# A change to a kernel

A Trainium2 kernel in raw Bass. Each change is traced through the code before it is run; then its result is given, and at the end why.

## The inputs

From the reference program:

~~~python
D_MODEL = 1024
BATCH = 1
SEQ = 512
DEPTH = 2
DEC_BATCH = 8
DEC_SEQ = 16
PAST_LEN = 256
CHUNK = 64
Q_BLOCK = 128
N_A = DEPTH // 2
N_B = DEPTH - N_A
SB_HEADS = 16
SB_HEAD_DIM = D_MODEL // SB_HEADS
SB_WIDTH = SB_HEADS * SB_HEAD_DIM
DA_HEADS = 8
DA_HEAD_DIM = D_MODEL // (2 * DA_HEADS)
DA_V_DIM = 2 * DA_HEAD_DIM
DA_WIDTH = DA_HEADS * DA_V_DIM
DA_QK_WIDTH = DA_HEADS * 2 * DA_HEAD_DIM
ROT_DIM = DA_HEAD_DIM // 4
ROPE_THETA = 500000.0
NORM_EPS = 1e-6
MASK_VALUE = -1e30
kernel_name = "yoco_stickbreak_diffattn_stream_step"
_drawn_inputs = setup_inputs
def setup_inputs(seed: int = 0) -> dict:
    key = jax.random.key(seed)
    ks = jax.random.split(key, 32)
    f32 = jnp.float32
    D = D_MODEL
    sd = D ** -0.5
    def nrm(k, shape, s=1.0):
        return jax.random.normal(k, shape, f32) * s
    def gain(k, shape):
        return 1.0 + 0.05 * jax.random.normal(k, shape, f32)
    return {
        "x_prompt": nrm(ks[0], (BATCH, SEQ, D)),
        "x_sample": nrm(ks[1], (DEC_BATCH, DEC_SEQ, D)),
        "c_prompt": nrm(ks[2], (BATCH, D)),
        "c_sample": nrm(ks[3], (DEC_BATCH, D)),
        "cache_a_k": nrm(ks[4], (N_A, DEC_BATCH, PAST_LEN, SB_HEADS, SB_HEAD_DIM)),
        "cache_a_v": nrm(ks[5], (N_A, DEC_BATCH, PAST_LEN, SB_HEADS, SB_HEAD_DIM)),
        "cache_b_k": nrm(ks[6], (DEC_BATCH, PAST_LEN, DA_HEADS, 2, DA_HEAD_DIM)),
        "cache_b_v": nrm(ks[7], (DEC_BATCH, PAST_LEN, DA_HEADS, DA_V_DIM)),
        "ln_pre_a": gain(ks[8], (N_A, D)),
        "ln_post_a": gain(ks[9], (N_A, D)),
        "mod_w_a": nrm(ks[10], (N_A, D, 3 * D), sd),
        "mod_b_a": nrm(ks[11], (N_A, 3 * D), 0.02),
        "w_in_a": nrm(ks[12], (N_A, D, 4 * SB_WIDTH), sd),
        "w_out_a": nrm(ks[13], (N_A, SB_WIDTH, D), SB_WIDTH ** -0.5),
        "ln_kv": gain(ks[14], (D,)),
        "mod_w_kv": nrm(ks[15], (D, 2 * D), sd),
        "mod_b_kv": nrm(ks[16], (2 * D,), 0.02),
        "w_kv_b": nrm(ks[17], (D, DA_QK_WIDTH + DA_WIDTH), sd),
        "ln_pre_b": gain(ks[18], (N_B, D)),
        "ln_post_b": gain(ks[19], (N_B, D)),
        "mod_w_b": nrm(ks[20], (N_B, D, 3 * D), sd),
        "mod_b_b": nrm(ks[21], (N_B, 3 * D), 0.02),
        "w_in_b": nrm(ks[22], (N_B, D, DA_QK_WIDTH + DA_WIDTH), sd),
        "w_out_b": nrm(ks[23], (N_B, DA_WIDTH, D), DA_WIDTH ** -0.5),
        "lambda_q1": nrm(ks[24], (N_B, DA_HEAD_DIM), 0.1),
        "lambda_k1": nrm(ks[25], (N_B, DA_HEAD_DIM), 0.1),
        "lambda_q2": nrm(ks[26], (N_B, DA_HEAD_DIM), 0.1),
        "lambda_k2": nrm(ks[27], (N_B, DA_HEAD_DIM), 0.1),
        "subln_b": gain(ks[28], (N_B, DA_V_DIM)),
    }
def setup_inputs(seed=0):
    import zlib
    import numpy as np
    out = dict(_drawn_inputs(seed))
    spreads = {}
    factors = {'mod_b_kv': 2.701, 'lambda_q1': 5.746, 'lambda_k1': 8.0}
    for name, (base, spread) in spreads.items():
        noise = np.random.default_rng([zlib.crc32(name.encode()), seed]).standard_normal(out[name].shape)
        drawn = base * np.exp(spread * noise) if base else spread * noise
        out[name] = __import__('jax').numpy.asarray(drawn.astype(out[name].dtype))
    for name, factor in factors.items():
        out[name] = (out[name] * factor).astype(out[name].dtype)
    return out
~~~

## The kernel

This version passes the check below. Parts that the changes do not touch are left out, as marked.

~~~python
import math
from contextlib import ExitStack
import numpy as np
import concourse.bass as bass
from concourse import mybir
from concourse.alu_op_type import AluOpType as ALU
F32 = mybir.dt.float32
BF16 = mybir.dt.bfloat16
F32R = mybir.dt.float32r
ACT = mybir.ActivationFunctionType
AX = mybir.AxisListType
P = 128
D = 1024
KT = D // P
SEQ = 512
NT = SEQ // P
NSEQ = 8
NEW = 16
TT = NT + 1
TOK = TT * P
PAST = 256
PK = PAST // P
KEYS = PAST + NEW
PAIRS = 8
HD = 64
NC = 512
ROWS = 1 + NSEQ
SCALE = HD ** -0.5
EPS = 1e-6
# ... lines 30 to 33 left out
HEAD = 8
# ... lines 35 to 65 left out
def build(nc, i, o):
    ctx = ExitStack()
    with ctx:
        def sb(name, shape, dt=F32):
            return ctx.enter_context(nc.sbuf_tensor(name, shape, dt))
        def sem(name):
            return ctx.enter_context(nc.semaphore(name))
# ... lines 73 to 78 left out
        X, RA, RB, RC, RD, KN = (region(20) for _ in range(6))
# ... lines 80 to 86 left out
        def cut(r, a, /, **dims):
            names = " ".join(dims)
            return sub(r, a, math.prod(dims.values())).rearrange(f"p ({names}) -> p {names}", **dims)
        hhl = sb("h_parts", [P, 2, KT, TOK], F32R)
        whl = sb("w_parts", [P, 2, 2, 2 * NC], F32R)
        hhi, hlo = hhl[:, 0], hhl[:, 1]
# ... lines 93 to 97 left out
        const = sb("const", [P, C_N])
        ident = const[:, C_ID:C_ID + P]
        maskf = cut(WR, 12, n=3 * P + NEW)
        maskb = sb("maskb", [P, 2 * P + NEW + P], BF16)
        mask_sb, mask_da = maskb[:, 0:P], maskb[:, P:2 * P]
        mask_new, identb = maskb[:, 2 * P:2 * P + NEW], maskb[:, 2 * P + NEW:]
        lnT = sb("lnT", [P, 3, KT])
        biasT = sb("biasT", [P, 6, KT])
        ss = sb("ss", [P, 2 * TT])
        rstd = sb("rstd", [P, 2 * TT])
        small = sb("small", [P, 64])
        ysq = sb("ysq", [P, 2, TT])
# ... lines 110 to 115 stand in the diff
        lamv = cut(RH, 1.5, a=4, d=HD)
        gvec = [[sub(X, 8 * l + 4 * b, D) for b in range(2)] for l in range(2)]
        def msum(m):
            return sub(RH, 3, NC) if m % 2 == 0 else sub(RC, 16, NC) if m < 4 else sub(X, 16, NC)
        xh, h32a = tok(KN), feat(RB)
        kT, qT, gT, v, knat, qnat = feat(RA), feat(RB), feat(RC), tok(RD), tok(KN), tok(RC)
        xh2, hkv32, hb32 = tok(RC), feat(RD), feat(RB)
        kbT, qbT, vb, kbn, qbn, obuf = feat(RA), feat(RB), tok(RD), tok(KN), tok(X), tok(X)
        ysb = tok(KN)
        junk = [sub(RH, 2 * b, NC) for b in range(2)]
        qz = cut(WR, 8, b=2, h=2, n=NC)
        AT = cut(KN, 0, h=2, j=NT, q=NC)
# ... lines 128 to 132 left out
        vnew = [sub(KN, 16, D), sub(RD, 16, D)]
        ktc = [cut(X, 8.5 * b, k=PAIRS, n=KEYS) for b in range(2)]
        qb = cut(X, 17, k=PAIRS, n=32)
        sbeta, sstay, sex = (cut(WR, 8 + 2.25 * b, g=2, n=KEYS) for b in range(3))
        sAT = cut(RH, 0, g=2, k=3, n=P)
        kcb = [cut(WR, 0, k=PK, n=D), cut(RD, 0, k=PK, n=D)]
        vcb = [kbT[:, 4 * b:4 * b + 4, 0:SEQ].rearrange("p (k c) n -> p k c n", c=2) for b in range(2)]
        vnewb = [qbT[:, 2 * b:2 * b + 2, 0:SEQ] for b in range(2)]
        ktcb = [cut(KN, 8.5 * b, k=PAIRS, n=KEYS) for b in range(2)]
        qbb = cut(KN, 17, k=PAIRS, n=32)
        WTW = P + NEW
# ... lines 144 to 150 stand in the diff
            "av": i["cache_a_v"].rearrange("a s (k p) h d -> (a s) p k (h d)", p=P),
            "bk": i["cache_b_k"].rearrange("s (k p) h c d -> s p k (h c d)", p=P),
            "bv": i["cache_b_v"].rearrange("s (k p) h d -> s p k (h d)", p=P),
        }
        out_p = {
# ... lines 156 to 175 left out
        chunks = [("ak", wa, 2), ("ak", wa, 3), ("av", wa, 4), ("av", wa, 5), ("aq", wa, 0), ("aq", wa, 1),
# ... lines 177 to 179 left out
        SL = 4
        A0, YA, B0, YB = 0, 6, 8, 14
        dst_of = {"ak": knat, "av": v, "aq": qnat, "bk": kbn, "bv": vb, "bq": qbn}
        freed, count = {}, {"act": 0, "dve": 0}
        for ci, (kind, _, _) in enumerate(chunks):
# ... lines 185 to 203 left out
        s_const, s_mask, s_x, s_c, s_vec = sem("const_in"), sem("mask_in"), sem("x_in"), sem("c_in"), sem("vectors_in")
        s_maskb, s_silu_c, s_cz, s_lam, s_lamx, s_sub = (sem(n) for n in (
            "masks_cast", "silu_c", "c_zeroed", "lambda_dots", "lambda_exp", "subln_scaled"))
        s_gb, s_first = sem("gate_vectors_in"), [sem(f"first_in{n}") for n in range(4)]
        s_w, s_mw = [sem(f"weights_in{b}") for b in range(2)], [sem(f"mod_weights_in{b}") for b in range(2)]
        s_whi, s_wlo, s_wu = sem("w_high"), sem("w_low"), sem("w_slot_used")
        s_mu, s_macc, s_msum, s_mout, s_mdone = (sem(n) for n in (
            "mod_slot_used", "mod_first_summed", "mod_partial_read", "mod_out", "mod_read"))
        s_dve = sem("dve_chain")
        s_ss, s_var, s_sqrt, s_rstd, s_xh, s_xhA = (sem(n) for n in (
            "squares_summed", "variance", "sqrt_done", "rstd_ready", "normed_dve", "normed_act"))
# ... lines 215 to 221 stand in the diff
            "y_variance", "y_sqrt", "x_updated", "x_back", "x_spilled"))
        s_gact, s_gate = sem("gate_silu"), sem("gated")
        s_zero = sem("zeroed")
        s_gw = [[sem(f"g_weights_in{l}{b}") for b in range(2)] for l in "ab"]
        s_ghi, s_glo, s_g, s_gr = ([sem(f"g_{n}_{l}") for l in "ab"] for n in ("w_high", "w_low", "projected", "read"))
        a_qz, a_vst, a_z, a_sig, a_ex, a_mul, a_t, a_at, a_av, a_or = (sem("a_" + n) for n in (
            "q_staged", "v_staged", "z_ready", "sigmoids", "scanned", "a_ready", "t_ready", "at_ready", "o_ready", "o_read"))
        c_kt, c_krA, c_krV, c_q, c_z, c_sig, c_ex, c_mul, c_t, c_at, c_av, c_or = (sem("c_" + n) for n in (
            "k_transposed", "k_read_act", "k_read_dve", "q_staged", "z_ready", "sigmoids", "scanned",
            "a_ready", "t_ready", "at_ready", "o_ready", "o_read"))
        c_k, c_v, c_vn = ([sem(f"c_{n}_in{b}") for b in range(2)] for n in ("k", "v", "vnew"))
        b_qz, b_s, b_mx, b_nb, b_p, b_rc, b_c1, b_w, b_t, b_wt, b_o, b_or = (sem("b_" + n) for n in (
            "q_staged", "s_ready", "max", "neg_max", "p_ready", "reciprocal", "coefficient", "w_ready", "t_ready",
            "wt_ready", "o_ready", "o_read"))
        (d_kt, d_krA, d_krV, d_q, d_s, d_mx, d_nb, d_p, d_rc, d_rs, d_cm, d_wt, d_wtr, d_o, d_or) = (
            sem("d_" + n) for n in ("k_transposed", "k_read_act", "k_read_dve", "q_staged", "s_ready",
                                    "max", "neg_max", "p_ready", "reciprocal", "row_scale", "combiner", "wt_ready",
                                    "wt_read", "o_ready", "o_read"))
        d_k, d_v, d_vn, d_out = ([sem(f"d_{n}{b}") for b in range(2)] for n in ("k_in", "v_in", "vnew_in", "o_out"))
        s_osq, s_oss, s_ov, s_osr, s_og, s_oin, s_out = (sem(n) for n in (
            "o_squares", "o_sums", "o_var", "o_sqrt", "o_scaled", "o_sample_in", "y_stored"))
        def wait_slot_used(eng, n):
            ci, s = divmod(n, SL)
            if s == SL - 1:
                eng.wait_ge(s_pj, TT * (ci + 1))
            else:
                eng.wait_ge(s_wu, (SL - 1) * ci + s + 1)
        def wait_read(eng, ci, t):
            for e, v_ in freed[ci, t]:
                eng.wait_ge({"act": s_pjA, "dve": s_pjV}[e], v_)
        def wait_chunk_read(eng, ci):
            for t in (TT - 2, TT - 1):
                wait_read(eng, ci, t)
        ALL = [("s", 0), ("s", 1)] + [("p", k) for k in range(KT)]
# ... lines 256 to 260 left out
        tr_of, uses = {}, []
        for st, groups, banks in STAGES:
# ... lines 263 to 271 left out
        def wait_tr_read(eng, n):
            for e in uses[n][0]:
                eng.wait_ge({"act": s_trA, "dve": s_trV}[e], tr_done(n, e))
        def wait_group_read(eng, st, grp):
            wait_tr_read(eng, next(n for n, g in tr_of[st] if g == grp))
        def wait_stage_read(eng, st):
            n = tr_of[st][-1][0]
            for e, s_ in (("act", s_trA), ("dve", s_trV)):
                if tr_done(n, e):
                    eng.wait_ge(s_, tr_done(n, e))
        def tr_dst(dst, grp):
            kind, k = grp
            return dst[:, k, 0:SEQ] if kind == "p" else dst[:, 4 * k:4 * k + 4, SEQ:TOK]
        def tr_bank(n, grp):
            b = ps[uses[n][1]]
            return b[:, :] if grp[0] == "p" else b[:, :].rearrange("p (a n) -> p a n", a=4)
        beside = {}
        for k, idx in ((0, 5), (0, 6), (1, 7), (1, 8), (2, 9)):
            beside.setdefault((A0, k), []).append(("xa", idx))
            beside.setdefault((B0, k), []).append(("xb", idx))
        for idx in range(len(ALL)):
            beside.setdefault((A0 + 2, idx + 1) if idx < 7 else (A0 + 3, idx - 6), []).append(("ka", idx))
            beside.setdefault((YB - 2, idx // 2), []).append(("kb", idx))
        for idx in range(len(HALVES[0])):
            beside.setdefault((YA - 1, idx + 1), []).append(("q1a", idx))
            beside.setdefault((YB - 1, idx + 3), []).append(("q1b", idx))
        H_BASE = {"xa": 0, "ya": KT, "kv": 2 * KT, "b": 3 * KT, "yb": 4 * KT}
        h_src = {"xa": h32a, "ya": feat(RB), "kv": hkv32, "b": hb32, "yb": gT}
        def split_ready(eng, name, k):
            if name in ("xa", "kv"):
                st = "xa" if name == "xa" else "xb"
                wait_group_read(eng, st, ("p", k))
                wait_group_read(eng, st, ("s", k // 4))
            elif name == "ya":
                eng.wait_ge(s_gate, k + 1)
            elif name == "b":
# ... lines 308 to 314 stand in the diff
        def beside_slot(n):
            return [g for k in (2 * (n % SL), 2 * (n % SL) + 1) for g in beside.get((n // SL, k), []) if g[0] in tr_out]
        block = ctx.enter_context(nc.Block())
        @block.sync
        def _(sp):
# ... lines 320 to 327 left out
            sp.dma_start(subs[:, :], i["subln_b"].rearrange("a (n b) -> (a n) b", b=1)).then_inc(s_vec, 16)
# ... lines 329 to 332 left out
            def load(n):
                ci, s = divmod(n, SL)
                if n >= 2:
                    sp.wait_ge(s_wlo, n - 1)
# ... lines 337 to 342 left out
            for l, (bias, ln) in enumerate(((i["mod_b_a"], i["ln_post_a"]), (i["mod_b_b"], i["ln_post_b"]))):
                sp.dma_start(gvec[l][0], bias[0, 2 * D:3 * D].partition_broadcast(P)).then_inc(s_gb, 16)
# ... lines 345 to 444 left out
        def _(pool):
# ... lines 446 to 478 left out
            with pool.Fori(0, PAIRS // 2) as it:
                for b in range(2):
# ... lines 481 to 483 left out
                    nc.gpsimd.tensor_copy(vst[:, b], v[:, 0:NT, bass.ts(p, P)]).then_inc(a_vst, 1)
# ... lines 485 to 499 left out
            with pool.Fori(0, PAIRS // 2) as it:
                for b in range(2):
                    stage_q(it * 2 + b, b, qbT, b_qz, b_s, NT)
            pool.wait_ge(b_or, HEAD + NT * PAIRS)
            zero(qbb)
            zero(swT[:, :, P:WTW])
            with pool.Fori(0, NSEQ // 2) as it:
                for b in range(2):
# ... lines 508 to 514 stand in the diff
            nc.scalar.activation(cT[:, :, 0:ROWS], cin, ACT.Silu).then_inc(s_silu_c, 1)
            act.wait_ge(s_lam, 1)
            nc.scalar.activation(small[:, 2:4], small[:, 0:2], ACT.Exp).then_inc(s_lamx, 1)
            def square_sums(stage, dst, ready):
                for t in range(TT):
                    ready(t)
                    nc.scalar.activation(dst[:, t, :], x[:, t, :], ACT.Square,
                                         accum_out=ss[:, TT * stage + t:TT * stage + t + 1]).then_inc(s_ss, 1)
                act.wait_ge(s_var, stage + 1)
                nc.scalar.activation(ss[:, TT * stage:TT * (stage + 1)], ss[:, TT * stage:TT * (stage + 1)],
                                     ACT.Sqrt).then_inc(s_sqrt, 1)
                act.wait_ge(s_rstd, stage + 1)
                for t in NORM_ACT:
                    nc.scalar.activation(dst[:, t, :], x[:, t, :], ACT.Copy, scale=rstd[:, TT * stage + t:TT * stage + t + 1])\
                        .then_inc(s_xhA, 1)
            def w_high(n):
                if n >= SL * len(chunks):
                    return
                act.wait_ge(s_w[n % 2], 16 * (n // 2 + 1))
                if n >= 2:
                    wait_slot_used(act, n - 2)
# ... lines 536 to 542 stand in the diff
                    for e, v_ in freed[ci, t]:
                        if e != "act":
                            continue
                        act.wait_ge(s_pj, TT * ci + t + 1)
                        if kind[0] == "y":
                            act.wait_ge(s_pjA, v_ - 1)
                            nc.scalar.activation(junk[t % 2], ps[t][:, :], ACT.Square,
                                                 accum_out=ysq[:, c, t:t + 1]).then_inc(s_pjA, 1)
                        else:
                            nc.scalar.activation(dst_of[kind][:, t, NC * (c % 2):NC * (c % 2 + 1)], ps[t][:, :],
                                                 ACT.Copy).then_inc(s_pjA, 1)
            def read_group(stage, idx, dst):
                n, grp = tr_of[stage][idx]
                if "act" in uses[n][0]:
                    act.wait_ge(s_tr, n + 1)
                    nc.scalar.activation(tr_dst(dst, grp), tr_bank(n, grp), ACT.Copy).then_inc(s_trA, 1)
            def stream(c0, c1, split=1):
                for n in range(SL * c0, SL * c1):
                    if SL * c0 + split <= n + 1 < SL * c1:
                        w_high(n + 1)
                    for stage, idx in beside_slot(n):
                        read_group(stage, idx, tr_out[stage])
                    if n % SL == SL - 1:
                        read(n // SL)
                    if n // SL == 11:
                        for k in range(2 * (n % SL), 2 * (n % SL) + 2):
                            h_high("b", k)
# ... lines 570 to 577 left out
            def modulate(stage, name, dst, vs):
                for idx, (n, (kind, k)) in enumerate(tr_of[stage]):
                    if "act" in uses[n][0]:
                        act.wait_ge(s_tr, n + 1)
# ... lines 582 to 685 left out
            def exps(p, u):
# ... lines 687 to 689 left out
                for c in range(2):
                    nc.scalar.activation(pr[:, u % 2, c, 0:w], ps[2 * (u % 2) + c][:, 0:w], ACT.Exp,
                                         bias=small[:, 16 + 4 * u + c:17 + 4 * u + c], scale=SCALE,
                                         accum_out=small[:, 32 + 4 * u + c:33 + 4 * u + c]).then_inc(b_p, 1)
            def read_wt(p, u):
# ... lines 695 to 697 left out
                nc.scalar.activation(wT[:, u % 2, 0:w], ps[4 + u % 2][:, 0:w], ACT.Copy).then_inc(b_wt, 1)
            def read_o(p, u):
                act.wait_ge(b_o, p * NT + (HEAD + u + 1))
                nc.scalar.activation(obuf[:, NT - 1 - u, bass.ts(p, P)], ps[6][:, 0:P], ACT.Copy,
                                     scale=small[:, 34 + 4 * u:35 + 4 * u]).then_inc(b_or, 1)
# ... lines 703 to 719 left out
            with act.Fori(0, PAIRS // 2 - 1) as it:
                for b in range(2):
                    pair_b(it * 2 + b, b, True)
            pair_b(PAIRS - 2, 0, True)
            pair_b(PAIRS - 1, 1, False)
            def exps_s(s):
                for g in range(2):
                    act.wait_ge(d_nb, s * 2 + (HEAD + g + 1))
# ... lines 728 to 734 stand in the diff
                act.wait_ge(d_o, s + HEAD)
                nc.scalar.activation(swT[:, 0:2, 0:P], ps[4][:, 0:2 * P].rearrange("p (k n) -> p k n", k=2), ACT.Copy)
# ... lines 737 to 742 stand in the diff
            act.wait_ge(b_or, HEAD + NT * PAIRS)
            act.wait_ge(b_w, HEAD + NT * PAIRS)
            read_k(ktcb, d_kt, d_krA, 0, 0)
# ... lines 746 to 772 stand in the diff
            chain = [0]
            def link(ins):
                chain[0] += 1
# ... lines 776 to 782 stand in the diff
                a, b = TT * stage, TT * (stage + 1)
                dve.wait_ge(s_ss, b)
                nc.vector.tensor_scalar(ss[:, a:b], ss[:, a:b], 1.0 / D, EPS, ALU.mult, ALU.add).then_inc(s_var, 1)
                dve.wait_ge(s_sqrt, stage + 1)
                nc.vector.reciprocal(rstd[:, a:b], ss[:, a:b]).then_inc(s_rstd, 1)
                dve.wait_ge(s_rstd, stage + 1)
                for t in NORM_DVE:
                    nc.vector.tensor_scalar(dst[:, t, :], x[:, t, :], rstd[:, a + t:a + t + 1], None, ALU.mult)\
# ... lines 791 to 799 left out
            def finish_task(n):
# ... lines 801 to 803 left out
                if c < 4:
# ... lines 805 to 809 left out
                    if vi % 2 == 0:
                        nc.vector.tensor_tensor(dst, src, bias, ALU.add).then_inc(s_mdone, 1)
                    else:
# ... lines 813 to 815 left out
                        nc.vector.tensor_tensor(dst, dst, ln, ALU.mult).then_inc(s_mdone, 1)
                else:
                    layer = 0 if group == "a" else 1
                    half = slice(NC * (c - 4), NC * (c - 3))
                    dve.wait_ge(s_gb, 64)
                    dst = G[layer][:, r, half]
                    link(nc.vector.tensor_tensor(dst, ps[7][:, :], gvec[layer][0][:, half], ALU.add))
                    nc.vector.tensor_tensor(dst, dst, gvec[layer][1][:, half], ALU.mult).then_inc(s_mdone, 1)
            def w_low(n):
                if n >= SL * len(chunks):
                    return
                dve.wait_ge(s_whi, n + 1)
                nc.vector.tensor_tensor(whl[:, n % 2, 1, :], wraw[n % 2], whl[:, n % 2, 0, :].bitcast(F32), ALU.subtract)\
# ... lines 829 to 835 stand in the diff
                for t in range(TT):
                    for e, v_ in freed[ci, t]:
                        if e != "dve":
                            continue
                        dve.wait_ge(s_pj, TT * ci + t + 1)
# ... lines 841 to 845 left out
                        if kind[0] == "y":
                            gate = G[int(ci >= YB)][:, int(t == NT), NC * c:NC * (c + 1)]
                            nc.vector.tensor_tensor(dst, ps[t][:, :], gate, ALU.mult).then_inc(s_pjV, 1)
                        else:
                            nc.vector.tensor_copy(dst, ps[t][:, :]).then_inc(s_pjV, 1)
            def read_group(stage, idx, dst):
                n, grp = tr_of[stage][idx]
                if "dve" in uses[n][0]:
                    dve.wait_ge(s_tr, n + 1)
                    nc.vector.tensor_copy(tr_dst(dst, grp), tr_bank(n, grp)).then_inc(s_trV, 1)
            def stream(c0, c1, split=1):
                for n in range(SL * c0, SL * c1):
                    ci, s = divmod(n, SL)
                    if SL * c0 + split <= n + 1 < SL * c1:
                        w_low(n + 1)
                    if n == SL * (YB - 1):
                        wait_chunk_read(dve, YB - 2)
                        rotate(qbn, gate0, 0, PAIRS)
                    for stage, idx in beside_slot(n):
                        read_group(stage, idx, tr_out[stage])
                    todo = tasks_of(ci - 1) if ci < YA else []
                    if s < len(todo):
                        finish_task(todo[s])
                    if s == SL - 1:
                        if ci < YA:
                            read_partial(4 + ci)
                        read(ci)
                    if ci == 11:
                        h_low("b", 2 * s)
                        h_low("b", 2 * s + 1)
                    if n == SL * 10 - 1:
                        wait_chunk_read(dve, 9)
                        rotate(kbn, gate0, 0, 2 * PAIRS)
# ... lines 879 to 1068 left out
            def combine(p, u):
                w = P * (NT - u)
                l, r, c1 = 32 + 4 * u, 34 + 4 * u, 48 + u
                dve.wait_ge(b_p, p * (2 * NT) + (HEAD + 2 * u + 2))
                dve.wait_ge(b_or, p * NT + (HEAD + u + 1 - NT))
                nc.vector.reciprocal(small[:, r:r + 2], small[:, l:l + 2]).then_inc(b_rc, 1)
                dve.wait_ge(b_rc, p * NT + (HEAD + u + 1))
                nc.vector.scalar_tensor_tensor(small[:, c1:c1 + 1], small[:, l:l + 1], small[:, r + 1:r + 2], neglam[:, :],
                                               ALU.mult, ALU.mult).then_inc(b_c1, 1)
                dve.wait_ge(b_c1, p * NT + (HEAD + u + 1))
                nc.vector.scalar_tensor_tensor(pr[:, u % 2, 0, 0:w], pr[:, u % 2, 1, 0:w], small[:, c1:c1 + 1],
                                               pr[:, u % 2, 0, 0:w], ALU.mult, ALU.add).then_inc(b_w, 1)
# ... lines 1081 to 1097 left out
            def soft_s(s):
                for g in range(2):
                    dve.wait_ge(d_s, s * 2 + (HEAD + g + 1))
                    nc.vector.tensor_reduce(small[:, 16 + g:17 + g], ps[2 + g][:, 0:KEYS], AX.X, ALU.max).then_inc(d_mx, 1)
                    dve.wait_ge(d_mx, s * 2 + (HEAD + g + 1))
                    nc.vector.tensor_scalar(small[:, 18 + g:19 + g], small[:, 16 + g:17 + g], -SCALE, None, ALU.mult)\
                        .then_inc(d_nb, 1)
                for g in range(2):
                    dve.wait_ge(d_p, s * 2 + (HEAD + g + 1))
                    nc.vector.reciprocal(small[:, 22 + g:23 + g], small[:, 20 + g:21 + g]).then_inc(d_rc, 1)
                    dve.wait_ge(d_rc, s * 2 + (HEAD + g + 1))
                    nc.vector.tensor_tensor(small[:, 24 + g:25 + g], small[:, 22 + g:23 + g], sgn[:, :], ALU.mult).then_inc(d_rs, 1)
# ... lines 1110 to 1115 stand in the diff
            with dve.Fori(0, NSEQ // 2 - 1) as it:
# ... lines 1117 to 1145 stand in the diff
            for s in (a_z, a_t, a_av, c_kt, c_z, c_t, c_av, b_s, b_t, b_o, d_kt, d_s, d_wt, d_o, *s_g):
                pe.sem_inc(s, HEAD)
            mm, tp = nc.tensor.matmul, nc.tensor.transpose
            def parts(out, a, w, start, stop):
                (ah, al), (wh, wl) = a, w
                mm(out, ah, wh, start=start, stop=False)
                mm(out, ah, wl, start=False, stop=False)
                return mm(out, al, wh, start=False, stop=stop)
            def second(n):
# ... lines 1155 to 1160 left out
                if c < 4:
                    for f in range(4):
                        last = mm(bank[:, ROWS * f:ROWS * (f + 1)], m[rows, P * f:P * (f + 1)],
                                  const[rows, C_SEL:C_SEL + ROWS], start=True, stop=True)
                else:
                    c0 = (C_EXP, C_EXS)[r]
                    last = mm(bank[:, :], const[rows, c0:c0 + P], m[rows], start=True, stop=True)
                last.then_inc(s_mout, 1)
            def first_mod(n):
# ... lines 1170 to 1172 left out
                for kk in range(2):
                    for j in range(4):
                        last = mm(ps[n % 2][32 * j:32 * j + 32, :], cT[:, 4 * kk + j, :], first[n][:, 4 * kk + j, :],
                                  start=kk == 0, stop=kk == 1)
                last.then_inc(s_macc, 1)
            def side_mods(ci, s):
# ... lines 1179 to 1181 left out
                for b in range(2):
                    pe.wait_ge(s_mw[b], 16 * (n + 1))
                    for kk in range(2):
                        j = 2 * b + kk
                        last = mm(ps[5][32 * j:32 * j + 32, :], cT[:, 2 * s + kk, :], mraw[b][:, kk, :],
                                  start=s == 0, stop=s == SL - 1, skip_group_check=True)
                last.then_inc(s_mu, 1)
            def turn(stage, idx):
                src = tr_src[stage]
                n, (kind, k) = tr_of[stage][idx]
                same = [m for m in range(n) if uses[m][1] == uses[n][1]]
                if same:
                    wait_tr_read(pe, same[-1])
                for b in range(4):
                    t, f = (b, k) if kind == "p" else (NT, 4 * k + b)
                    if stage in ("xa", "xb"):
                        ready, mine = (s_xh, NORM_DVE) if t in NORM_DVE else (s_xhA, NORM_ACT)
                        pe.wait_ge(ready, len(mine) * int(stage == "xb") + mine.index(t) + 1)
                    last = tp(ps[uses[n][1]][:, P * b:P * (b + 1)], src[:, t, P * f:P * (f + 1)], ident)
                last.then_inc(s_tr, 1)
            tr_src = {"xa": xh, "ka": knat, "q1a": qnat, "q2a": qnat, "xb": xh2, "kb": kbn, "q1b": qbn, "q2b": qbn, "og": obuf}
# ... lines 1203 to 1227 stand in the diff
                        side_mods(ci, s)
                    todo = tasks_of(ci - 1) if ci < YA else []
                    if s < len(todo):
                        if todo[s] == 4:
                            wait_stage_read(pe, "xa")
# ... lines 1233 to 1244 left out
            def gate(l, p, b, n):
                half, kq = divmod(n, 4)
                if n == 0:
                    pe.wait_ge(s_glo[l], p + (HEAD + 1))
                if kq == 0:
                    pe.wait_ge(s_gr[l], p * 2 + (HEAD + half))
                w = [whl[:, b, a, :].rearrange("p (k n) -> p k n", k=KT) for a in range(2)]
                for k in (2 * kq, 2 * kq + 1):
                    tt = slice(320 * half, 320 * (half + 1))
                    last = parts(ps[7][:, 0:320], (w[0][:, k, :], w[1][:, k, :]), (hhi[:, k, tt], hlo[:, k, tt]),
                                 k == 0, k == KT - 1)
                if kq == 3:
                    last.then_inc(s_g[l], 1)
# ... lines 1258 to 1270 left out
            def turn_a(p, u):
# ... lines 1272 to 1274 left out
                for j in range(q + 1):
                    last = tp(ps[4 + u % 2][:, P * j:P * (j + 1)], beta[:, u % 4, P * j:P * (j + 1)], ident)
                last.then_inc(a_t, 1)
            def values_a(p, b):
# ... lines 1279 to 1281 left out
                for j in range(NT):
                    for h in range(2):
                        last = mm(ps[6][HD * h:HD * (h + 1), P * j:SEQ], vst[:, b, j, HD * h:HD * (h + 1)],
# ... lines 1285 to 1307 left out
            def turn_k(kcs, k_in, ready, done, s, b):
                pe.wait_ge(k_in[b], (s - b) * 8 + 16)
                for c in range(4):
                    pe.wait_ge(done[c % 2], s * 2 + (HEAD + c // 2))
                    for a in range(2):
                        for k in range(PK):
                            last = tp(ps[c % 2][:, PAST * a + P * k:PAST * a + P * (k + 1)],
                                      kcs[b][:, k, P * (2 * c + a):P * (2 * c + a + 1)], ident)
                    last.then_inc(ready, 1)
            def scores_s(s, ktcs, b, q, k_read, staged, ready, free, add_mask):
# ... lines 1318 to 1320 left out
                for g in range(2):
                    pe.wait_ge(free, s * 2 + (HEAD + g - 1))
                    for j in range(4):
                        last = mm(ps[2 + g][32 * j:32 * j + 32, 0:KEYS], q[:, 4 * g + j, :], ktcs[b][:, 4 * g + j, :],
                                  start=True, stop=True, skip_group_check=True)
                    if add_mask:
                        last = mm(ps[2 + g][:, PAST:KEYS], identb, mask_new, start=False, stop=True, skip_group_check=True)
                    last.then_inc(ready, 1)
            def sample_a(s, b, more):
                if more:
                    turn_k(kc, c_k, c_kt, (c_krA, c_krV), s + 1, 1 - b)
                for g in range(2):
                    pe.wait_ge(c_mul, s * 2 + (HEAD + g + 1))
                    pe.wait_ge(c_at, s * 2 + (HEAD + g - 1))
                    for k in range(3):
                        w = P if k < 2 else NEW
                        last = tp(ps[4 + g][0:w, P * k:P * (k + 1)], sbeta[:, g, P * k:P * k + w], ident)
# ... lines 1338 to 1342 left out
                for g in range(2):
                    pe.wait_ge(c_at, s * 2 + (HEAD + g + 1))
                    pe.wait_ge(c_or, s * 2 + (HEAD + g - 1))
                    for a in range(4):
# ... lines 1347 to 1350 left out
                        last = mm(out, vnew[b][0:NEW, pair], sAT[0:NEW, g, 2, :], start=False, stop=True)
# ... lines 1352 to 1373 left out
            def scores_b(p, b, u):
# ... lines 1375 to 1379 left out
                for c in range(2):
                    mm(ps[2 * (u % 2) + c][:, 0:w], qz[:, b, c, P * q:P * (q + 1)], kbT[:, p, 0:w], start=True, stop=True)
                    last = mm(ps[2 * (u % 2) + c][:, P * q:w], identb, mask_da, start=False, stop=True, skip_group_check=True)
                last.then_inc(b_s, 1)
            def turn_b(p, u):
                pe.wait_ge(b_w, p * NT + (HEAD + u + 1))
                pe.wait_ge(b_wt, p * NT + (HEAD + u - 1))
                for j in range(NT - u):
                    last = tp(ps[4 + u % 2][:, P * j:P * (j + 1)], pr[:, u % 2, 0, P * j:P * (j + 1)], ident)
                last.then_inc(b_t, 1)
            def values_b(p, u):
                pe.wait_ge(b_wt, p * NT + (HEAD + u + 1))
                pe.wait_ge(b_or, p * NT + (HEAD + u))
                for j in range(NT - u):
                    last = mm(ps[6][:, 0:P], wT[:, u % 2, P * j:P * (j + 1)], vb[:, j, bass.ts(p, P)],
# ... lines 1395 to 1419 left out
            def sample_b(s, b, more):
                if more:
                    turn_k(kcb, d_k, d_kt, (d_krA, d_krV), s + 1, 1 - b)
                pe.wait_ge(d_cm, s * 2 + (HEAD + 2))
                pe.wait_ge(d_wtr, s + HEAD)
                for k in range(3):
                    w = P if k < 2 else NEW
                    for g in range(2):
                        last = mm(ps[4][0:w, P * k:P * (k + 1)], spr[:, g, P * k:P * k + w], cmat[:, g, :],
                                  start=g == 0, stop=g == 1)
                last.then_inc(d_wt, 1)
                if more:
                    scores_s(s + 1, ktcb, 1 - b, qbb, (d_krA, d_krV), d_q, d_s, d_p, False)
                pe.wait_ge(d_v[b], (s - b) * 16 + 32)
                pe.wait_ge(d_vn[b], (s - b) * 8 + 16)
                pe.wait_ge(d_wtr, s + (HEAD + 1))
                pe.wait_ge(d_or, s + HEAD)
                for g in range(2):
                    for k in range(3):
                        w = P if k < 2 else NEW
                        for j in range(4):
                            hh = 4 * g + j
                            v_ = vcb[b][:, k, g, P * j:P * (j + 1)] if k < 2 else vnewb[b][0:NEW, g, P * j:P * (j + 1)]
                            last = mm(ps[5][32 * j:32 * j + 32, P * g:P * (g + 1)], swT[0:w, k, NEW * hh:NEW * hh + 32], v_,
                                      start=k == 0, stop=k == 2, skip_group_check=True)
                last.then_inc(d_o, 1)
            pe.wait_ge(s_zero, 11)
            pe.wait_ge(b_or, HEAD + NT * PAIRS)
            turn_k(kcb, d_k, d_kt, (d_krA, d_krV), 0, 0)
            scores_s(0, ktcb, 0, qbb, (d_krA, d_krV), d_q, d_s, d_p, False)
            with pe.Fori(0, NSEQ // 2 - 1) as it:
                for b in range(2):
                    sample_b(it * 2 + b, b, True)
            sample_b(NSEQ - 2, 0, True)
# ... lines 1454 to 1461 stand in the diff
_OUTS = [("y_p", (1, SEQ, D)), ("y_s", (NSEQ, NEW, D)), ("ak_p", (1, 1, SEQ, 16, HD)), ("av_p", (1, 1, SEQ, 16, HD)),
         ("bk_p", (1, SEQ, 8, 2, HD)), ("bv_p", (1, SEQ, 8, P)), ("ak_s", (1, NSEQ, NEW, 16, HD)),
         ("av_s", (1, NSEQ, NEW, 16, HD)), ("bk_s", (NSEQ, NEW, 8, 2, HD)), ("bv_s", (NSEQ, NEW, 8, P))]
def kernel(**inputs):
    import concourse.bacc as _bacc
    from concourse.bass_utils import run_bass_kernel_spmd as _run
    a = {k: np.ascontiguousarray(x) for k, x in inputs.items()}
    def columns(rows):
        return np.ascontiguousarray(rows.reshape(-1, KT, P).transpose(2, 0, 1))
# ... lines 1471 to 1481 left out
    ins = {n: nc.dram_tensor(f"in_{n}", x.shape, F32, kind="ExternalInput").ap() for n, x in arrays.items()}
    outs = {n: nc.dram_tensor(f"out_{n}", shape, F32, kind="ExternalOutput").ap() for n, shape in _OUTS}
    ins["x_scratch"] = nc.dram_tensor("x_scratch", (P, TT, D), F32, kind="Internal").ap()
    ins["o_scratch"] = nc.dram_tensor("o_scratch", (NSEQ, NEW, 2, 4, P), F32, kind="Internal").ap()
# ... lines 1486 to 1488 left out
~~~

## The check

Each version is built for the chip and then run in the instruction-level simulator with its race detector on. The run must end, and the outputs must be finite and agree with the reference within bounds. A version can fail by a data race, a semaphore race, a deadlock, NaN or inf, wrong values, a read of memory that it has not written, or a refusal by the build. The simulator fills memory that was never written with NaN and refuses most reads of bytes that still belong to an earlier tile. The race detector takes semaphore waits and drains, with what follows from them, as order. Queue order serves between TensorE's matmuls and transposes, except in the row-tile case below; on another engine it does not order a compute instruction's write after an earlier compute instruction's read, whatever the distance. It also counts as data races, when nothing orders them, two engines on one PSUM bank and 32-partition quadrant, reads included; two matmuls from different row tiles of one tiling mode into one bank and quadrant; and two Pool instructions in which different Q7 cores both read or both write the same 16 partitions, the cores being counted from each operand's start partition. A wait on an engine's compute instruction covers its earlier compute instructions. Most reads of SBUF or PSUM bytes last written under another tensor's name are refused, padding included.

## Change 1, to the kernel above

~~~diff
--- before.py
+++ after.py
@@ -110,6 +110,7 @@
         yvar = sb("yvar", [P, 3, TT])
         neglam = sb("neglam", [P, 1])
         sgn = sb("sgn", [P, 1])
+        osum = sb("osum", [P, TT * PAIRS])
         subs = sb("subs", [P, 1])
         first = [cut(r, 0, k=KT, n=NC) for r in (RA, RB, RC, RD)]
         cT, cin = cut(RH, 0, k=KT, r=32), cut(RH, 1, k=KT, r=ROWS)
@@ -144,7 +145,7 @@
         swT = cut(KN, 18, k=3, n=WTW)
         gate0 = G[0][:, :, :].rearrange("p a n -> p (a n)")
         spr, cmat, osb = cut(gate0, 0, g=2, n=KEYS), cut(gate0, 3, g=2, n=P), cut(gate0, 4, b=2, n=2 * P)
-        sq = cut(gate0, 0, b=2, n=D)
+        osq = qbT[:, 4:6, 0:SEQ]
         ps = [ctx.enter_context(nc.psum_tensor(f"bank{b}", [P, NC], F32)) for b in range(8)]
         caches = {
             "ak": i["cache_a_k"].rearrange("a s (k p) h d -> (a s) p k (h d)", p=P),
@@ -215,7 +216,7 @@
         NORM_DVE, NORM_ACT = (4, 0, 2), (1, 3)
         s_tr, s_trA, s_trV = sem("transposed"), sem("transposed_read_act"), sem("transposed_read_dve")
         s_pj, s_pjA, s_pjV = sem("projected"), sem("projected_read_act"), sem("projected_read_dve")
-        s_hhi, s_hlo = sem("h_high"), sem("h_low")
+        s_hhi, s_hlo, s_hhs, s_hls = sem("h_high"), sem("h_low"), sem("h_high_samples"), sem("h_low_samples")
         s_stored = {n: sem("stored_" + n) for n in ("ak", "av", "bk", "bv")}
         s_rot = sem("rotated")
         s_yv, s_ysr, s_x2, s_xr, s_xs = (sem(n) for n in (
@@ -308,7 +309,8 @@
                 wait_slot_used(eng, SL * 11 + k // 2)
             else:
                 wait_group_read(eng, "og", ("p", k))
-                wait_group_read(eng, "og", ("s", k // 4))
+        def h_columns(name):
+            return slice(0, SEQ if name == "yb" else TOK)
         def split_behind(idx):
             return {2: 0, 3: 1, 4: 2, 5: 3, 7: 4, 8: 5, 9: 6}.get(idx)
         tr_out = {"ka": kT, "q1a": qT, "kb": kbT, "q1b": qbT}
@@ -508,7 +510,7 @@
                     stage_new(it * 2 + b, b, kbT, qbT, ktcb, qbb, d_q, d_s)
         @block.scalar
         def _(act):
-            for s in (a_sig, a_at, c_sig, c_krA, c_at, b_p, b_wt, b_or, d_p, d_krA, d_wtr, d_or, *d_out, *s_ghi, *s_gr):
+            for s in (a_sig, a_at, c_sig, c_krA, c_at, b_p, b_wt, b_or, d_p, d_krA, d_wtr, d_or, s_osq, *d_out, *s_ghi, *s_gr):
                 act.sem_inc(s, HEAD)
             act.wait_ge(s_c, 16)
             act.wait_ge(s_cz, 1)
@@ -536,7 +538,8 @@
                 nc.scalar.activation(whl[:, n % 2, 0, :], wraw[n % 2], ACT.Copy).then_inc(s_whi, 1)
             def h_high(name, k):
                 split_ready(act, name, k)
-                nc.scalar.activation(hhi[:, k, :], h_src[name][:, k, :], ACT.Copy).then_inc(s_hhi, 1)
+                n = h_columns(name)
+                nc.scalar.activation(hhi[:, k, n], h_src[name][:, k, n], ACT.Copy).then_inc(s_hhi, 1)
             def read(ci):
                 kind, c = chunks[ci][0], chunks[ci][2]
                 for t in range(TT):
@@ -728,7 +731,10 @@
                     act.wait_ge(d_wt, s + HEAD)
                     nc.scalar.activation(spr[:, g, :], ps[2 + g][:, 0:KEYS], ACT.Exp, bias=small[:, 18 + g:19 + g],
                                          scale=SCALE, accum_out=small[:, 20 + g:21 + g]).then_inc(d_p, 1)
-            def sample_b(s, b, more):
+            def squares(t):
+                act.wait_ge(s_oss, t + HEAD)
+                nc.scalar.activation(osq, obuf[:, t, :].rearrange("p (c n) -> p c n", c=2), ACT.Square).then_inc(s_osq, 1)
+            def sample_b(s, b, more, tile=None):
                 if more:
                     read_k(ktcb, d_kt, d_krA, s + 1, 1 - b)
                 act.wait_ge(d_wt, s + (HEAD + 1))
@@ -737,6 +743,8 @@
                 nc.scalar.activation(swT[0:NEW, 2, 0:P], ps[4][0:NEW, 2 * P:3 * P], ACT.Copy).then_inc(d_wtr, 1)
                 if more:
                     exps_s(s + 1)
+                if tile is not None:
+                    squares(tile)
                 act.wait_ge(d_o, s + (HEAD + 1))
                 act.wait_ge(d_out[b], (s - b) * 32 + HEAD)
                 nc.scalar.activation(osb[:, b], ps[5][:, 0:2 * P], ACT.Copy).then_inc(d_or, 1)
@@ -746,27 +754,30 @@
             exps_s(0)
             with act.Fori(0, NSEQ // 2 - 1) as it:
                 for b in range(2):
-                    sample_b(it * 2 + b, b, True)
-            sample_b(NSEQ - 2, 0, True)
+                    sample_b(it * 2 + b, b, True, (it * 1, None)[b])
+            sample_b(NSEQ - 2, 0, True, NT - 1)
+            def head_root(columns, n):
+                act.wait_ge(s_ov, n)
+                nc.scalar.activation(osum[:, columns], osum[:, columns], ACT.Sqrt).then_inc(s_osr, 1)
+            head_root(slice(0, NT * PAIRS), 1)
             sample_b(NSEQ - 1, 1, False)
             act.wait_ge(s_gr[1], HEAD + 2 * PAIRS)
             w_high(SL * YB)
-            for b in range(2):
-                act.wait_ge(d_out[b], HEAD + 16 * 4 * NSEQ // 2)
-            act.wait_ge(d_wt, HEAD + NSEQ)
-            for t in range(TT):
-                if t == NT:
-                    act.wait_ge(s_oin, 16)
-                if t >= 2:
-                    act.wait_ge(s_oss, t - 1)
-                nc.scalar.activation(sq[:, t % 2, :], obuf[:, t, :], ACT.Square).then_inc(s_osq, 1)
-            act.wait_ge(s_ov, 1)
-            nc.scalar.activation(small[:, 0:40], small[:, 0:40], ACT.Sqrt).then_inc(s_osr, 1)
+            w_high(SL * YB + 1)
             for k in range(KT):
                 nc.scalar.activation(gT[:, k, :], gT[:, k, :], ACT.Silu).then_inc(s_gact, 1)
-            for k in range(KT):
+            act.wait_ge(s_oin, 16)
+            squares(NT)
+            for k in range(KT // 2):
                 h_high("yb", k)
-            stream(YB, len(chunks))
+            head_root(slice(NT * PAIRS, TT * PAIRS), 2)
+            for k in range(KT // 2, KT):
+                h_high("yb", k)
+            for j in range(2):
+                wait_group_read(act, "og", ("s", j))
+                part = (slice(None), slice(4 * j, 4 * j + 4), slice(SEQ, TOK))
+                nc.scalar.activation(hhi[part], gT[part], ACT.Copy).then_inc(s_hhs, 1)
+            stream(YB, len(chunks), 2)
             y_root(1)
         @block.vector
         def _(dve):
@@ -776,7 +787,7 @@
                 ins.then_inc(s_dve, 1)
                 dve.wait_ge(s_dve, chain[0])
             for s in (a_ex, a_mul, a_or, c_ex, c_mul, c_or, c_krV, b_mx, b_nb, b_rc, b_c1, b_w, d_mx, d_nb, d_rc, d_rs,
-                      d_cm, d_krV, *s_glo):
+                      d_cm, d_krV, s_oss, *s_glo):
                 dve.sem_inc(s, HEAD)
             nc.vector.memset(cT[:, :, ROWS:32], 0.0).then_inc(s_cz, 1)
             def norm(stage, dst):
@@ -829,7 +840,8 @@
                     .then_inc(s_wlo, 1)
             def h_low(name, k):
                 dve.wait_ge(s_hhi, H_BASE[name] + k + 1)
-                nc.vector.tensor_tensor(hlo[:, k, :], h_src[name][:, k, :], hhi[:, k, :].bitcast(F32), ALU.subtract)\
+                n = h_columns(name)
+                nc.vector.tensor_tensor(hlo[:, k, n], h_src[name][:, k, n], hhi[:, k, n].bitcast(F32), ALU.subtract)\
                     .then_inc(s_hlo, 1)
             def read(ci):
                 kind, c = chunks[ci][0], chunks[ci][2]
@@ -1110,6 +1122,10 @@
                     dve.wait_ge(d_rs, s * 2 + (HEAD + g + 1))
                     nc.vector.tensor_scalar(cmat[:, g, :], const[:, C_PAIR + P * g:C_PAIR + P * (g + 1)],
                                             small[:, 24 + g:25 + g], None, ALU.mult).then_inc(d_cm, 1)
+            def head_sums(t):
+                dve.wait_ge(s_osq, t + (HEAD + 1))
+                out = osum[:, bass.ts(t, PAIRS)]
+                nc.vector.tensor_reduce(out, osq.rearrange("p c (h e) -> p c h e", e=P), AX.X, ALU.add).then_inc(s_oss, 1)
             dve.wait_ge(b_or, HEAD + NT * PAIRS)
             read_k(ktcb, d_kt, d_krV, 0, 0)
             soft_s(0)
@@ -1117,29 +1133,47 @@
                 for b in range(2):
                     read_k(ktcb, d_kt, d_krV, it * 2 + (b + 1), 1 - b)
                     soft_s(it * 2 + (b + 1))
+                    if b == 0:
+                        head_sums(it)
             read_k(ktcb, d_kt, d_krV, NSEQ - 1, 1)
             soft_s(NSEQ - 1)
+            head_sums(NT - 1)
+            def head_variance(c0, c1):
+                dve.wait_ge(s_oss, HEAD + c1)
+                c = slice(PAIRS * c0, PAIRS * c1)
+                nc.vector.tensor_scalar(osum[:, c], osum[:, c], 1.0 / P, EPS, ALU.mult, ALU.add).then_inc(s_ov, 1)
+            def head_norm(n, c0, c1):
+                c = slice(PAIRS * c0, PAIRS * c1)
+                dve.wait_ge(s_osr, n)
+                link(nc.vector.reciprocal(osum[:, c], osum[:, c]))
+                for t in range(c0, c1):
+                    o3 = obuf[:, t, :].rearrange("p (h e) -> p h e", h=PAIRS)
+                    rms = osum[:, PAIRS * t:PAIRS * (t + 1)].unsqueeze(2).to_broadcast([P, PAIRS, P])
+                    nc.vector.tensor_tensor(o3, o3, rms, ALU.mult).then_inc(s_og, 1)
+            def gate_groups(groups):
+                for n, grp in groups:
+                    dve.wait_ge(s_tr, n + 1)
+                    dve.wait_ge(s_gact, KT + (KT if grp[0] == "s" else grp[1] + 1))
+                    nc.vector.scalar_tensor_tensor(tr_dst(gT, grp), tr_bank(n, grp), subs[:, 0:1], tr_dst(gT, grp),
+                                                   ALU.mult, ALU.mult).then_inc(s_trV, 1)
+            head_variance(0, NT)
+            head_norm(1, 0, NT)
             w_low(SL * YB)
-            for t in range(TT):
-                dve.wait_ge(s_osq, t + 1)
-                nc.vector.tensor_reduce(small[:, 8 * t:8 * t + 8], sq[:, t % 2, :].rearrange("p (h e) -> p h e", h=PAIRS),
-                                        AX.X, ALU.add).then_inc(s_oss, 1)
-            dve.wait_ge(s_oss, TT)
-            nc.vector.tensor_scalar(small[:, 0:40], small[:, 0:40], 1.0 / P, EPS, ALU.mult, ALU.add).then_inc(s_ov, 1)
-            dve.wait_ge(s_osr, 1)
-            link(nc.vector.reciprocal(small[:, 0:40], small[:, 0:40]))
-            for t in range(TT):
-                o3 = obuf[:, t, :].rearrange("p (h e) -> p h e", h=PAIRS)
-                nc.vector.tensor_tensor(o3, o3, small[:, 8 * t:8 * t + 8].unsqueeze(2).to_broadcast([P, PAIRS, P]), ALU.mult)\
-                    .then_inc(s_og, 1)
-            for n, grp in tr_of["og"]:
-                dve.wait_ge(s_tr, n + 1)
-                dve.wait_ge(s_gact, KT + (KT if grp[0] == "s" else grp[1] + 1))
-                nc.vector.scalar_tensor_tensor(tr_dst(gT, grp), tr_bank(n, grp), subs[:, 0:1], tr_dst(gT, grp), ALU.mult, ALU.mult)\
-                    .then_inc(s_trV, 1)
-            for k in range(KT):
+            gate_groups(tr_of["og"][:KT])
+            head_sums(NT)
+            head_variance(NT, TT)
+            for k in range(KT // 2):
                 h_low("yb", k)
-            stream(YB, len(chunks))
+            w_low(SL * YB + 1)
+            head_norm(2, NT, TT)
+            gate_groups(tr_of["og"][KT:])
+            for j in range(2):
+                dve.wait_ge(s_hhs, j + 1)
+                part = (slice(None), slice(4 * j, 4 * j + 4), slice(SEQ, TOK))
+                nc.vector.tensor_tensor(hlo[part], gT[part], hhi[part].bitcast(F32), ALU.subtract).then_inc(s_hls, 1)
+            for k in range(KT // 2, KT):
+                h_low("yb", k)
+            stream(YB, len(chunks), 2)
             residual(1)
         @block.tensor
         def _(pe):
@@ -1203,25 +1237,37 @@
             natural_ready = {"ka": lambda: wait_chunk_read(pe, A0 + 1), "q1a": lambda: wait_chunk_read(pe, YA - 2),
                              "kb": lambda: pe.wait_ge(s_rot, 1), "q1b": lambda: pe.wait_ge(s_rot, 2)}
             def project(ci, name):
-                for s in range(SL):
+                steps = [(k, t) for k in range(KT) for t in range(TT)]
+                if ci == YB:
+                    late = [(k, NT) for k in range(KT // 2)]
+                    early = [(k, t) for k in range(KT // 2) for t in range(NT)]
+                    steps = early + late + steps[TT * KT // 2:]
+                for k, t in steps:
+                    s, kk = divmod(k, 2)
                     n = SL * ci + s
-                    pe.wait_ge(s_wlo, n + 1)
-                    w = [whl[:, n % 2, a, :].rearrange("p (k n) -> p k n", k=2) for a in range(2)]
-                    for kk in range(2):
-                        k = 2 * s + kk
+                    if ci == YB and (k, t) == late[0]:
+                        for idx in range(KT, len(ALL)):
+                            pe.wait_ge(s_og, TT)
+                            turn("og", idx)
+                    if t == 0:
+                        if kk == 0:
+                            pe.wait_ge(s_wlo, n + 1)
                         for stage, idx in beside.get((ci, k), []):
                             if idx == 0:
                                 natural_ready[stage]()
                             turn(stage, idx)
                         pe.wait_ge(s_hlo, H_BASE[name] + k + 1)
-                        for t in range(TT):
-                            if k == 0 and ci:
-                                wait_read(pe, ci - 1, t)
-                            tt = slice(P * t, P * (t + 1))
-                            last = parts(ps[t][:, :], (hhi[:, k, tt], hlo[:, k, tt]), (w[0][:, kk, :], w[1][:, kk, :]),
-                                         k == 0, k == KT - 1)
-                            if k == KT - 1:
-                                last.then_inc(s_pj, 1)
+                    if t == NT and name == "yb":
+                        pe.wait_ge(s_hls, k // 4 + 1)
+                    if k == 0 and ci:
+                        wait_read(pe, ci - 1, t)
+                    w = [whl[:, n % 2, a, :].rearrange("p (k n) -> p k n", k=2)[:, kk, :] for a in range(2)]
+                    tt = slice(P * t, P * (t + 1))
+                    last = parts(ps[t][:, :], (hhi[:, k, tt], hlo[:, k, tt]), w, k == 0, k == KT - 1)
+                    if k == KT - 1:
+                        last.then_inc(s_pj, 1)
+                    if kk == 0 or t < NT:
+                        continue
                     if s < SL - 1:
                         last.then_inc(s_wu, 1)
                     if ci < YA:
@@ -1454,8 +1500,8 @@
             sample_b(NSEQ - 1, 1, False)
             pe.wait_ge(d_or, HEAD + NSEQ)
             pe.wait_ge(s_gr[1], HEAD + 2 * PAIRS)
-            for idx in range(len(ALL)):
-                pe.wait_ge(s_og, NT if idx < KT else TT)
+            pe.wait_ge(s_og, NT)
+            for idx in range(KT):
                 turn("og", idx)
             for ci in range(YB, len(chunks)):
                 project(ci, "yb")
~~~

### Trace

1. Hunks in order.
- `osum` [P, 40] is a new tensor of 160 bytes per partition. `sq` in `gate0` goes, and `osq = qbT[:, 4:6, 0:SEQ]` replaces it.
- `s_hhs` and `s_hls` are added. `split_ready` for "yb" drops its sample wait, and `h_columns` limits "yb" to columns 0:512.
- ACT: `s_osq` gets HEAD; `h_high` is narrowed; `squares`, `head_root` and the `tile` argument are new; the old square loop goes with its `d_out` and `d_wt` waits; `w_high(57)` moves earlier; sample parts are copied under `s_hhs`; split becomes 2.
- DVE: `s_oss` gets HEAD; `h_low` is narrowed; `head_sums`, `head_variance`, `head_norm` and `gate_groups` are new; the order changes.
- PE: `project` is flattened to steps, with chunk YB reordered and two "og" turns moved inside it; only eight turns stay in front.

2. `osq` bytes. `qbT` is `feat(RB)`. `vnewb` takes rows 0 to 3, columns 0:512, and `osq` takes rows 4 and 5. Could Pool's `stage_q` still be reading pairs 4 and 5? ACT runs `act.wait_ge(b_or, HEAD + NT * PAIRS)` before the sample loop; `b_or` comes after the scores that use the staged q, so those reads precede. The sample queries are in columns 512 onward, which are disjoint. Each read follows ACT's own write through the same view. Any DMA into RB in omitted lines cannot be judged.

3. Tile numbers. The ACT loop has `it` = 0, 1, 2 with `(it * 1, None)[b]`, giving tiles 0, 1, 2; `sample_b(NSEQ - 2, 0, True, NT - 1)` gives 3. DVE calls `head_sums(it)` at b == 0, then `head_sums(NT - 1)`: the same set.
Semaphores: `squares(0)` waits `s_oss` 8, met by the initial increment, and leaves `s_osq` 9; `head_sums(0)` waits 9 and leaves `s_oss` 9; `squares(1)` waits 9. Middle trip t=2: waits 10, leaves 11, DVE waits 11. t=3: leaves 12 on both. Write after read and read after write on `osq` are both covered by waits.

4. Can ACT and DVE block each other there? At sample s=0 ACT issues `exps_s(1)` before `squares(0)`, while DVE does `soft_s(1)`, fed by those exps, before `head_sums(0)`. At the end DVE does `soft_s(7)`, `head_sums(3)`, `head_variance(0, NT)`, which waits `s_oss` 12; ACT finishes `sample_b(6)`, waits `s_ov` 1, takes the root, and goes to `sample_b(7)`. `soft_s(7)` depends on `exps_s(7)` inside `sample_b(6)`, which has been issued. No cycle.

5. Operands. Square input [P, 2, 512] matches `osq` [P, 2, 512]. The reduction reads [P, 2, 4, 128] over X and writes `osum[:, 8t:8t+8]`: eight results for eight places, though the output is not split as (2, 4). Does the build insist on equal rank? The printed lines do not settle it; element counts agree, and the Trainium skill does not say. The order c, h is head order 0 to 7, so the values are right.

6. `osum` use. Sqrt on columns 0:32 waits `s_ov` 1, on 32:40 `s_ov` 2. The reciprocal waits `s_osr`, and `link` orders it before the multiplies, which the Trainium skill's VectorE page demands: its DRAIN does not make same-engine read-after-write safe. Columns 32:40 are first written by `head_sums(4)` and then used. In-place writes of `obuf` follow `s_osr`, an ACT increment after all the squares concerned.

7. Removed waits on `d_out` and `d_wt`. They kept the old `sq` off `spr`, `cmat` and `osb` in `gate0`. `osq` lies elsewhere, and the printed YB code uses `G[1]`, so nothing printed loses its cover. The tile-4 square still has `act.wait_ge(s_oin, 16)`.

8. Early `w_high(57)`: it waits `s_w[1]` at 464 and `wait_slot_used` 55, i.e. `s_pj` 70, already reached. The gates read both `whl` slots, but `s_gr[1]` at HEAD + 16 was awaited first. Could the load be late? `load(57)` waits `s_wlo` 56, from `w_low(55)`; the rest of the SP order is left out. `w_low(57)` waits `s_whi` 58.

9. YB handshake. DVE: prompt gate groups, `head_sums(4)`, variance, `h_low` 0 to 3, `w_low(57)`, `head_norm(2)`, sample groups, sample subtracts, `h_low` 4 to 7. ACT: Silu, `squares(4)`, `h_high` 0 to 3, root 2, `h_high` 4 to 7, sample copies. PE: eight turns, 16 early (k, t), two turns, late.
Does PE's early half need something issued behind the sample turns? k=2 needs `s_wlo` 58 and `s_hlo` for k 0 to 3: all before DVE waits for the sample turns. `head_norm(2)` raises `s_og` to 5, which the turns require. Late (0, 4) waits `s_hls` 1; ACT's copies wait only for the DVE group reads, and DVE's subtracts only for `s_hhs`. k=4 waits `s_hlo` 37, after the subtracts. It drains.

10. Slot counts. `steps[20:]` starts at (4, 0). `s_wu` rises at late (1, 4) to 43 and at late (3, 4) to 44. `w_high(58)` comes at n=57 under split 2 and waits 43; `w_low(58)` follows. No slot is overwritten before its late matmuls. For other chunks the flattened order keeps the old one: weight wait, turns, `s_hlo`, five tiles.

11. Banks of the two late turns. Banks 0 to 3 hold open sums then. Do the "og" groups 8 and 9 use one of those? The stage table is left out. Chunk-side work printed uses banks 5 and 7, and PE's waits before "og", `d_or` (bank 5) and `s_gr[1]` (bank 7), fit banks above 4, but do not prove it. If the turn used bank 4, `s_hls` would still put DVE's read ahead of the late start.

12. `hhi`/`hlo` halves. Prompt columns follow ("p", k) reads, sample columns follow ("s", j). PE reads samples only after `s_hls` 1 for k 0 to 3 and 2 for k 4 to 7; prompts after `s_hlo`. Old gate reads of `hhi` are behind `s_gr[1]` on ACT, and DVE inherits that through `s_hhi` and `s_hhs`. `s_gact` counts are unchanged.

13. Weighing. Nothing printed yields a certain fault. The riskiest new access is the pair of turns among open accumulations, resting on omitted banks; next the sample columns of `hhi` and `hlo`, closed by `pe.wait_ge(s_hls, k // 4 + 1)`. Remaining doubts are the bank table, the reduction's output rank and the SP order. A pass is the likeliest forecast.

Verdict before the run: it passes the check (chance of passing: 75 in 100).

### Result

The version passed the check.

## Why change 1 passed

A near version deadlocked:

~~~text
DeadlockException: Deadlock detected!
simulate(): machine quiescent with 20 timeline(s) still parked — deadlock:
  core 0 I-2429: parked on SemWait { wait: SyncWait { sync_type: semaphore, id: 235, ant_name: Some("o_var"), wait_mode: sem_ge_imm, wait_value: Some(2), wait_reg: None }, receive_overhead_ns: 8 }
  core 0 I-3999: parked on SemWait { wait: SyncWait { sync_type: semaphore, id: 234, ant_name: Some("o_sums"), wait_mode: sem_ge_imm, wait_value: Some(13), wait_reg: None }, receive_overhead_ns: 7 }
[cut]
~~~

From that version to this one:

~~~diff
--- before.py
+++ after.py
@@ -1161,4 +1161,5 @@
             w_low(SL * YB)
             gate_groups(tr_of["og"][:KT])
+            head_sums(NT)
             head_variance(NT, TT)
             for k in range(KT // 2):
~~~

The tightest place is the sample tile's norm in the tail, where ACT and DVE hand `osq` and `osum` back and forth. ACT's `squares(NT)` raises `s_osq` to HEAD + 5 = 13. DVE must answer with `head_sums(NT)`, which waits for 13, writes `osum[:, 32:40]` and raises `s_oss` from 12 to 13. `head_variance(NT, TT)` then waits `dve.wait_ge(s_oss, HEAD + c1)`, that is 13, and raises `s_ov` to 2, on which ACT's `head_root(slice(NT * PAIRS, TT * PAIRS), 2)` waits.

The near version lacks just the line `head_sums(NT)`. The four earlier calls leave `s_oss` at 12. Its message shows a wait on `o_sums` for 13 and a wait on `o_var` for 2: DVE's `head_variance` and ACT's second `head_root`. DVE waits for its own missing increment, ACT for DVE. The rule comes from the code and the message: a wait is met only if enough increments are issued that do not themselves depend on it.

The rest of the tail drains: what the late sample turns wait for needs, of PE's tail, only the eight earlier turns, and each late matmul follows `s_hls`.

The trace in hindsight. The forecast was right. Step 9 decided it, with `head_sums(4)` ahead of the variance; steps 3 and 4 supply the count of 12 before it, though the need for 13 was not spelled out. Step 2 (DMA into RB), step 8 (order of the SP loads) and step 11 (banks of the late turns) rested on left-out lines. The pass settles those for the simulator, and step 5's doubt about the reduction's output shape for the build and the simulator; on a chip they are not run.

To carry over. When a loop over tiles is split so that the last tile is handled later, count for that tile each increment against the threshold of its wait, and check that the producing call stands before the wait on the same queue.
